# A change to a kernel

A Trainium2 kernel in raw Bass. Each change is traced through the code before it is run; then its result is given, and at the end why.

## The inputs

From the reference program:

~~~python
D_MODEL = 1024
BATCH = 1
SEQ = 256
DEPTH = 2
HG_HEADS = 4
HG_DK = 128
HG_DV = 128
HG_F = HG_HEADS * HG_DK
HG_V = HG_HEADS * HG_DV
HG_CHUNK = 64
SB_HEADS = 8
SB_DH = 64
SB_W = SB_HEADS * SB_DH
SB_BLOCK = 128
PEER_HEADS = 8
PEER_NKEYS = 128
PEER_N = PEER_NKEYS * PEER_NKEYS
PEER_DKEY = 128
PEER_TOPK = 16
PEER_TOK_BLOCK = 16
DN_ALPHA = (2.0 * DEPTH) ** 0.25
DN_BETA = (8.0 * DEPTH) ** -0.25
LN_EPS = 1e-5
RMS_EPS = 1e-6
IN_SIZES = (HG_F, HG_F, HG_V, HG_V, SB_W, SB_W, SB_W, D_MODEL, D_MODEL)
IN_WIDTH = sum(IN_SIZES)
IN_SPLITS = tuple(int(s) for s in np.cumsum(IN_SIZES)[:-1])
GRID_W = 64
CTX_LEN = 256
N_MIXERS = 2
N_HEADS = 16
N_KV_HEADS = 4
HEAD_DIM = D_MODEL // N_HEADS
GROUP = N_HEADS // N_KV_HEADS
Q_DIM = N_HEADS * HEAD_DIM
KV_DIM = N_KV_HEADS * HEAD_DIM
WINDOW = 128
BLOCK = 128
ROPE_THETA = 10000.0
ROPE_QUARTER = HEAD_DIM // 4
CONV_WIDTH = 3
D_FF = 2816
N_MOD = 9
NEG_INF = -1e30
HALF_STEP = 0.5
_drawn_inputs = setup_inputs
def setup_inputs(seed=0):
    out = dict(first_inputs(seed))
    for name, value in second_inputs(seed + 1).items():
        if name != "x":
            out[name + "_2"] = value
    return out
def setup_inputs(seed=0):
    import zlib
    import numpy as np
    out = dict(_drawn_inputs(seed))
    spreads = {}
    factors = {'b_ada': 4.563, 'lb_logits': 8.0, 'hg_norm_g': 32.316, 'attn_sink_2': 8.0}
    for name, (base, spread) in spreads.items():
        noise = np.random.default_rng([zlib.crc32(name.encode()), seed]).standard_normal(out[name].shape)
        drawn = base * np.exp(spread * noise) if base else spread * noise
        out[name] = jnp.asarray(drawn.astype(out[name].dtype))
    for name, factor in factors.items():
        out[name] = (out[name] * factor).astype(out[name].dtype)
    return out
~~~

## The kernel

This version passes the check below. Parts that the changes do not touch are left out, as marked.

~~~python
import math
from contextlib import ExitStack
import numpy as np
import concourse.bass as bass
from concourse import mybir
F32 = mybir.dt.float32
U32 = mybir.dt.uint32
F32R = mybir.dt.float32r
ALU = mybir.AluOpType
ACT = mybir.ActivationFunctionType
AX_X = mybir.AxisListType.X
P = 128
D = 1024
KC = D // P
SEQ = 256
# ... lines 16 to 21 left out
SB_HEADS = 8
SB_DH = 64
PEER_HEADS = 8
TOPK = 16
# ... lines 26 to 36 left out
ADA_FIRST = 4
BESIDE_MIXERS = (12, 10)
MOD_BESIDE = 2
LEVELS = (64, 32, 16, 8, 4, 2, 1)
STRIP = 32
# ... lines 42 to 44 left out
V_BMOD = 0
# ... lines 46 to 51 left out
        self.sem = sem
        self.base = 0
    def at(self, k):
        return self.base + k
class Steps:
    def __init__(self, eng, count):
        self.eng, self.count, self.n = eng, count, count.base
    def tick(self, ins):
        ins.then_inc(self.count.sem, 1)
        self.n += 1
        self.count.base = self.n
    def wait(self):
        self.eng.wait_ge(self.count.sem, self.n)
    def link(self, ins):
        self.tick(ins)
        self.wait()
    def loop(self, turns, per_turn, body):
        start = self.n
        with self.eng.Fori(0, turns) as i:
            self.n = start + i * per_turn
            body(i)
        self.n = self.count.base = start + turns * per_turn
# ... lines 74 to 112 left out
        self.order, self.landed_before, self.tiles = order, landed_before, 0
class WeightStream:
    SLOTS = 4
    def __init__(self, raw, hi, lo, whole, landed, hi_made, lo_made, used, whole_used):
        self.raw, self.hi, self.lo, self.whole = raw, hi, lo, whole
# ... lines 118 to 124 left out
        self.issued = 0
    def add(self, name, n, chunks, cols, source, split=True, last=None, deep=False):
# ... lines 127 to 152 left out
    def group(self, after=0):
        at = self.now + after
        return self.groups[at] if 0 <= at < len(self.groups) else None
    def split_before(self, g):
        return sum(o.n for o in self.groups if o.split and o.first < g.first)
    def whole_before(self, g):
        return sum(o.n for o in self.groups if not o.split and o.first < g.first)
# ... lines 160 to 171 left out
        at = g.starts(t, 2 * half)
# ... lines 173 to 176 left out
    def load(self, sp, g, t, j, turn):
        depth = len(g.run.order)
        slot, _ = g.place(t, j, turn)
        for half in range(2):
# ... lines 181 to 187 left out
            dst = self.part(g, t, slot, half, c0, c1).rearrange("p (c n) -> p c n", n=g.cols)
            sp.dma_start(dst, g.source(t, c0, c1)).then_inc(self.landed[2 * slot + half], 32)
# ... lines 190 to 216 left out
        self.issued = 2
# ... lines 218 to 224 left out
    def split_hi(self, act, tile, quarters=range(QUARTERS)):
# ... lines 226 to 228 left out
        before = self.groups[self.groups.index(g) - 1]
# ... lines 230 to 280 left out
        unit, at = 2 * t + c0 // 4, c0 % 4
# ... lines 282 to 287 left out
def _build(nc, ctx, a, out):
# ... lines 289 to 309 left out
    before = sb("before", [P, P])
    before_neg = sb("before_neg", [P, P])
# ... lines 312 to 325 left out
    ps = ctx.enter_context(nc.psum_tensor("ps", [P, 4, 1024], F32))
# ... lines 327 to 330 left out
    def begin_parts(name, size, dt=F32R, side_size=0):
# ... lines 332 to 334 left out
        if side_size:
            side = inner.enter_context(nc.sbuf_tensor(f"side_{name}", [P, side_size], F32))
# ... lines 337 to 347 left out
        at, out_ = 0, []
# ... lines 349 to 364 left out
    vec_step = signal("vec_step")
    act_step = signal("act_step")
# ... lines 367 to 384 left out
    turned = signal("turned")
# ... lines 386 to 389 left out
    sb_lost = signal("stick_losses_made")
    sb_summed = signal("stick_losses_summed")
    sb_left = signal("stick_rest_made")
    sb_weighed = signal("stick_weights_made")
    sb_valued = signal("stick_values_summed")
    sb_kept = signal("stick_values_kept")
# ... lines 396 to 406 left out
    summed = signal("summed")
# ... lines 408 to 443 left out
    mod_rows = signal("mod_rows")
# ... lines 445 to 483 left out
        at = MOD_BESIDE * l
# ... lines 485 to 535 left out
    with nc.Block(no_gpsimd_drain=True) as block:
# ... lines 537 to 541 left out
        def _(dve):
            dve.wait_ge(act_step.sem, act_step.base)
# ... lines 544 to 561 left out
    def project_features(pe, t, bank, x_parts, j=None, turn=None, arrive=None):
# ... lines 563 to 634 left out
    def ada_modulation(l):
        n = ADA_FIRST
        dst, bias = adacol[:, l, :], vcol[:, 0, V_BADA + 48 * l:V_BADA + 48 * (l + 1)]
# ... lines 638 to 640 left out
        with nc.Block(no_gpsimd_drain=True) as block:
            @block.sync
            def _(sp):
                weights.feed(sp)
                for dst, src in ((tri, "k_tri"), (before, "k_before"), (before_neg, "k_before_neg"),
                                 (level_mask, "k_levels")):
                    sp.dma_start(dst[:], a[src]).then_inc(late_loaded.sem, 16)
# ... lines 648 to 685 left out
            def _(dve):
                def tile(t, j, turn):
                    if j == 1:
                        for back in (1, 0):
# ... lines 690 to 692 left out
                            dve.tensor_tensor(dst[:, at], ps[:, 1 - back, 512:516], bias[:, at],
# ... lines 694 to 699 left out
    def first_features(scale, shift, full):
        def register(block):
            split_first = weights.first_tile(weights.group())
            @block.scalar
            def _(act):
                act.wait_ge(cols_ready.sem, cols_ready.at(1))
                act.wait_ge(pe_done.sem, pe_done.at(1))
                for pair in range(KC // 2):
                    for c in (2 * pair, 2 * pair + 1):
                        ins = act.activation(full[:, c, :],
                                             ps[:, 2 + c // 4, c % 4 * SEQ:(c % 4 + 1) * SEQ],
                                             ACT.Identity, bias=shift(c), scale=scol[:, c:c + 1])
# ... lines 712 to 715 left out
            def _(dve):
                v = Steps(dve, vec_step)
                dve.tensor_scalar(scol[:], scale, 1.0, None, ALU.add).then_inc(cols_ready.sem, 1)
                weights.split_lo(dve, split_first, (0,))
                for pair in range(KC // 2):
# ... lines 721 to 723 left out
                    dve.tensor_tensor(hT_lo[:, at, :], full[:, at, :], hT_hi[:, at, :].bitcast(F32),
                                      ALU.subtract).then_inc(pair_split.sem, 1)
# ... lines 726 to 741 left out
    def context_norm(scale, shift, gain, full, experts, heads):
        normed = y_tok
        with nc.Block(no_gpsimd_drain=True) as block:
# ... lines 745 to 754 left out
            def _(act):
                s_ = Steps(act, act_step)
                for t in range(TT):
                    s_.link(act.activation(normed[:, t, :], z_tok[:, t, :], ACT.Square,
                                           accum_out=stat[:, t:t + 1]))
                act.activation(stat[:, 2:4], stat[:, 0:2], ACT.Sqrt, bias=eps[:], scale=1.0 / D) \
                   .then_inc(act_ready.sem, 1)
                act.wait_ge(vec_ready.sem, vec_ready.at(1))
                for t in range(TT):
                    act.activation(normed[:, t, :], z_tok[:, t, :], ACT.Copy,
                                   scale=stat[:, 4 + t:5 + t]).then_inc(act_ready.sem, 1)
                act.wait_ge(cols_ready.sem, cols_ready.at(1))
                for t in range(TT):
                    act.wait_ge(pe_done.sem, pe_done.at(t + 1))
                    for c in range(KC):
                        act.activation(full[:, c, t * P:(t + 1) * P], ps[:, t, c * P:(c + 1) * P],
                                       ACT.Identity, bias=shift(c), scale=scol[:, c:c + 1])
            @block.vector
            def _(dve):
                dve.scalar_tensor_tensor(out=scol[:], in0=scale, scalar=1.0, in1=gain,
# ... lines 775 to 786 left out
    def broadcast_row(pe, column, unit):
        for c in range(KC):
            mm = pe.matmul(ps[:, unit, c * P:(c + 1) * P], column(c).to_broadcast([P, P]), ident[:],
                           start=True, stop=True)
        return mm
    def input_projection(l, qa, sg, km, ia, ga, qb, kb, vb, B, cleared, beside_columns, entry):
# ... lines 793 to 796 left out
        with nc.Block(no_gpsimd_drain=True) as block:
# ... lines 798 to 812 left out
            def _(act):
                for t in range(n):
                    split_ahead(act=act, tile=(t, t % 2, t // 2))
                    if t == 1:
                        product_wait(act, t)
                        act.activation(sg.rearrange("p h t -> p (h t)"), ps[:, t % 2, :], ACT.Sigmoid)
                        act.activation(km.rearrange("p h t -> p (h t)"), ps[:, t % 2, :],
                                       ACT.Sigmoid, scale=-1.0).then_inc(unit_free[t % 2].sem, 1)
                    elif t == 3:
# ... lines 822 to 825 left out
                    elif t == 5:
# ... lines 827 to 830 left out
            def _(dve):
# ... lines 832 to 840 left out
                if l:
                    renew(dve, Steps(dve, vec_step), 1)
                for t in range(n):
                    split_ahead(dve=dve, tile=(t, t % 2, t // 2))
                    if t == 0:
                        for ap in cleared:
                            dve.memset(ap, 0.0)
                        beside_columns(dve, Steps(dve, vec_step))
# ... lines 849 to 866 left out
                    else:
                        dst = flat.get(t, tokens.get(t)).rearrange("p h t -> p (h t)")
                        dve.tensor_copy(dst, ps[:, t % 2, :]).then_inc(unit_free[t % 2].sem, 1)
        forget_scaled.base += 1
        forget_logged.base += 1
        act_ready.base += 1
        units_used(n)
        weights.end()
    class StickBreaking:
        GROUPS = SB_HEADS // 2
        WIDTH = SEQ + P
        def __init__(self, qb, kb, vb, obT, Y, L, S):
            self.qb, self.kb, self.vb, self.obT = qb, kb, vb, obT
# ... lines 880 to 888 stand in the diff
                    at = slice(64 * n, 64 * n + 64)
                    mm = pe.matmul(self.bank[n][:, cols], self.kb[at, g, keys], self.qb[at, g, queries],
                                   start=True, stop=True)
            mm.then_inc(sb_scored.sem, 1)
        def sums(self, pe, g):
            pe.wait_ge(sb_lost.sem, sb_lost.at(g + 1))
            for n in range(2):
                u, L = self.bank[n], self.L
                pe.matmul(u[:, 0:SEQ], tri[:], L[:, n, 0:SEQ], start=True, stop=False)
                pe.matmul(u[:, P:SEQ], ones[:], L[:, n, SEQ:], start=False, stop=True)
                mm = pe.matmul(u[:, SEQ:], tri[:], L[:, n, SEQ:], start=True, stop=True)
# ... lines 900 to 919 stand in the diff
            act.wait_ge(sb_left.sem, sb_left.at(g + 1))
            act.activation(self.S, self.S, ACT.Exp).then_inc(sb_weighed.sem, 1)
        def losses(self, dve, v, g):
            L = self.L
# ... lines 924 to 950 stand in the diff
        def keep_gate(act, t):
# ... lines 952 to 959 stand in the diff
            def _(sp):
# ... lines 961 to 981 stand in the diff
                    for b in range(blocks):
                        mm = pe.matmul(ps[:, (n + 1) % 2, b * P:(b + 1) * P],
# ... lines 984 to 999 stand in the diff
                        b = h * TT + t
                        dst = ps[:, 1, t * 512 + h * P:t * 512 + (h + 1) * P]
                        mm = pe.matmul(dst, scores[:, b * P:(b + 1) * P], ia[:, t, h * P:(h + 1) * P],
                                       start=True, stop=(t == 0))
                        if t == 1:
                            mm = pe.matmul(dst, cross[:, h * P:(h + 1) * P],
                                           ia[:, 0, h * P:(h + 1) * P], start=False, stop=True)
                mm.then_inc(pe_done.sem, 1)
                stick.values(pe, NL // 2)
            def between(pe, pair):
                if pair == 2:
                    pe.wait_ge(vec_ready.sem, vec_ready.at(4 + NL))
                    for h in range(HG_HEADS):
                        for t in range(TT):
                            mm = pe.transpose(ps[:, 0, h * SEQ + t * P:h * SEQ + (t + 1) * P],
                                              o[:, t, h * P:(h + 1) * P], ident[:])
                    mm.then_inc(pe_done.sem, 1)
                if pair == 3:
# ... lines 1018 to 1028 stand in the diff
                act.activation(stat[:, 8:16], stat[:, 0:8], ACT.Sqrt).then_inc(act_ready.sem, 1)
                beside.keep_rows(act)
            @block.vector
            def _(dve):
                v = Steps(dve, vec_step)
                q_all = qa.rearrange("p h t -> p (h t)")
                k_all = km.rearrange("p h t -> p (h t)")
                def take(n):
                    dve.wait_ge(pe_done.sem, pe_done.at(n + 1))
                    mask = level_mask[:, n, :].unsqueeze(1).to_broadcast([P, blocks, P])
                    v.link(dve.copy_predicated(
                        scores.rearrange("p (b t) -> p b t", t=P), mask,
                        ps[:, n % 2, :].rearrange("p (b t) -> p b t", t=P)))
                for n, m in enumerate(LEVELS):
                    nb = 1024 // (2 * m)
                    def halves(ap):
                        r = ap.rearrange("p (b two m) -> p b two m", two=2, m=m)
                        return r[:, :, 0, :], r[:, :, 1, :]
                    b_lo, b_hi = halves(B)
                    e_lo, e_hi = halves(E)
                    mid = b_lo[:, :, m - 1:m].to_broadcast([P, nb, m])
# ... lines 1050 to 1060 stand in the diff
                        dve.wait_ge(pe_done.sem, pe_done.at(n + 1))
                    v.link(dve.tensor_tensor(halves(qe)[1], halves(q_all)[1], e_hi, ALU.mult))
                    dve.tensor_tensor(halves(ke)[0], halves(k_all)[0], e_lo, ALU.mult) \
                       .then_inc(vec_ready.sem, 1)
                    dve.wait_ge(vec_ready.sem, vec_ready.at(1 + n))
                    if n % 2:
                        stick.rest(dve, v, n // 2)
                tiles = [ap.rearrange("p (h t m) -> p h t m", t=TT, m=P) for ap in (B, E, qe, ke, q_all, k_all)]
                tb, te, tq, tk, tqa, tka = tiles
# ... lines 1070 to 1077 stand in the diff
                dve.tensor_tensor(tk[:, :, 0, :], tka[:, :, 0, :], te[:, :, 0, :], ALU.mult) \
                   .then_inc(vec_ready.sem, 1)
                take(NL)
                stick.rest(dve, v, NL // 2)
                dve.wait_ge(pe_done.sem, pe_done.at(NL + 2))
                dve.tensor_copy(cross[:], ps[:, 0, 0:512]).then_inc(vec_ready.sem, 1)
                dve.wait_ge(pe_done.sem, pe_done.at(NL + 3))
                o_flat = o.rearrange("p t n -> p (t n)")
                dve.tensor_copy(o_flat, ps[:, 1, :]).then_inc(outputs_kept.sem, 1)
                dve.wait_ge(outputs_kept.sem, outputs_kept.at(1))
# ... lines 1088 to 1093 left out
                dve.wait_ge(act_ready.sem, act_ready.at(2 + NL))
                v.link(dve.reciprocal(stat[:, 16:24], stat[:, 8:16]))
                o_heads = o_flat.rearrange("p (b e) -> p b e", e=P)
                dve.tensor_tensor(o_heads, o_heads,
                                  stat[:, 16:24].unsqueeze(2).to_broadcast([P, 8, P]), ALU.mult) \
                   .then_inc(vec_ready.sem, 1)
                stick.keep(dve, v, NL // 2)
                dve.wait_ge(pe_done.sem, pe_done.at(4 + NL))
                for part in range(2):
                    for h in range(HG_HEADS):
                        gain = vcol[:, 3, V_HGG + 4 * l + h:V_HGG + 4 * l + h + 1]
                        src = ps[:, 0, h * SEQ:(h + 1) * SEQ]
                        if part == 0:
                            v.tick(dve.tensor_scalar(oaT[0][:, h, :], src, gain, None, ALU.mult))
                        else:
                            dve.scalar_tensor_tensor(
                                out=oaT[1][:, h, :], in0=src, scalar=gain,
                                in1=oaT[0][:, h, :].bitcast(F32), op0=ALU.mult, op1=ALU.subtract) \
                               .then_inc(outputs_split.sem, 1)
                    if part == 0:
                        v.wait()
                weights.split_lo(dve, ahead)
                beside.add_biases(dve, v)
# ... lines 1117 to 1152 left out
        cols_ready.base += 1 + NL
        vec_ready.base += 4 + NL
        act_ready.base += 2 + NL
        pe_done.base += 4 + NL
        stick.end()
        beside.end_phase()
    def residual_norm(dve, act_, v, pieces, gate, gain, shift):
# ... lines 1160 to 1175 left out
        for t in range(TT):
            v.link(dve.tensor_scalar(x_tok[:, t, :], x_tok[:, t, :], stat[:, 2 * t:2 * t + 1],
                                     stat[:, 8 + t:9 + t], ALU.subtract, ALU.mult))
            v.link(dve.tensor_tensor(x_tok[:, t, :], x_tok[:, t, :], gain, ALU.mult))
            v.tick(dve.tensor_tensor(x_tok[:, t, :], x_tok[:, t, :], shift, ALU.add))
    def load_rows(sp, l, k):
        sp.dma_start(rows[:, 1, :], a["ln_g"][l, k:k + 1, :].to_broadcast([P, D])) \
          .then_inc(loaded.sem, 16)
        sp.dma_start(rows[:, 2, :], a["ln_b"][l, k:k + 1, :].to_broadcast([P, D])) \
          .then_inc(loaded.sem, 16)
    def merge(block, l, oaT, obT, gates):
# ... lines 1187 to 1212 left out
        def _(dve):
            v = Steps(dve, vec_step)
            def split(pair):
                at = slice(2 * pair, 2 * pair + 2)
                dve.wait_ge(merged_rounded.sem, merged_rounded.at(pair + 1))
                dve.tensor_tensor(hT_lo[:, at, :], own[:, at, :], hT_hi[:, at, :].bitcast(F32),
                                  ALU.subtract).then_inc(merged_split.sem, 1)
# ... lines 1220 to 1247 left out
    def output_projection(block, l, ready, scale, shift, full):
# ... lines 1249 to 1276 left out
        def _(act):
# ... lines 1278 to 1286 left out
            for pair in range(KC // 2):
                act.wait_ge(pair_turned.sem, pair_turned.at(pair + 1))
                for c in (2 * pair, 2 * pair + 1):
                    ins = act.activation(full[:, c, :],
                                         ps[:, 2 + c // 4, c % 4 * SEQ:(c % 4 + 1) * SEQ],
                                         ACT.Identity, bias=bcol[:, c:c + 1],
                                         scale=scol[:, c:c + 1])
                ins.then_inc(pair_modulated.sem, 1)
        @block.vector
        def _(dve):
            v = Steps(dve, vec_step)
            def residual(t, k):
# ... lines 1299 to 1305 left out
                v.tick(dve.bn_stats(stat[:, at:at + 6], x_tok[:, t, cols]))
            split_ahead(dve=dve, tile=(0, 0, 0))
            v.tick(dve.scalar_tensor_tensor(out=bcol[:], in0=scale, scalar=1.0, in1=offset,
                                            op0=ALU.add, op1=ALU.mult))
            v.link(dve.scalar_tensor_tensor(out=scol[:], in0=scale, scalar=1.0, in1=gain,
# ... lines 1311 to 1315 left out
            for t in range(TT):
# ... lines 1317 to 1321 left out
                v.wait()
# ... lines 1323 to 1328 left out
                for part in range(1 + t):
                    n = D // (1 + t)
                    cols = slice(part * n, (part + 1) * n)
                    dve.tensor_scalar(normed[:, t, cols], x_tok[:, t, cols],
                                      stat[:, 2 * t:2 * t + 1], stat[:, 8 + t:9 + t],
                                      ALU.subtract, ALU.mult).then_inc(x_normed.sem, 1)
            for pair in range(KC // 2):
# ... lines 1336 to 1338 left out
                dve.tensor_tensor(hT_lo[:, at, :], full[:, at, :], hT_hi[:, at, :].bitcast(F32),
                                  ALU.subtract).then_inc(pair_split.sem, 1)
# ... lines 1341 to 1365 left out
    def peer_queries(block, l, hf_tok, pqT, keys, keysT, sc, arrive):
# ... lines 1367 to 1421 left out
        def _(dve):
            v = Steps(dve, vec_step)
# ... lines 1424 to 1427 left out
                v.link(dve.tensor_tensor(hf_tok[:, t, :], y_tok[:, t, :], rows[:, 0, :], ALU.mult))
                v.link(dve.tensor_tensor(hf_tok[:, t, :], hf_tok[:, t, :], rows[:, 1, :], ALU.add))
        keys_loaded.base += 32
        pe_done.base += 6
        act_ready.base += 4
        weights.end()
    class SideModulation:
        HOME = STRIP - 3
        def __init__(self, conditions, targets):
            self.conditions, self.targets = conditions, targets
# ... lines 1438 to 1444 stand in the diff
            v.tick(dve.tensor_copy(self.wide[:, :, self.HOME:self.HOME + self.conditions],
                                   cond[:, :, 0:self.conditions]))
        def halves(self, pe, first, last):
            for n in range(first, min(last, 2 * self.tiles)):
                t, half = n // 2, n % 2
                if half == 0:
                    self.sections = weights.sections(pe, t, t % 2, t // 2)
                start, chunks, (part,) = next(self.sections)
                at = self.HOME - self.conditions * t
                mm = strip_products(pe, 3, start, part, chunks, self.wide[:, :, at:at + STRIP], t == 0)
                weights.section_done(mm)
        def keep_rows(self, act):
            product_wait(act, self.tiles - 1)
            act.copy(self.row, ps[:, 3, 0:512]).then_inc(mod_rows.sem, 1)
        def turn_rows(self, pe):
            pe.wait_ge(mod_rows.sem, mod_rows.at(1))
            for b in range(4):
                mm = pe.matmul(self.turned[:, b, :], self.row[:, b * P:(b + 1) * P], strip_sum[:],
                               start=True, stop=True)
            mm.then_inc(mod_turned.sem, 1)
        def add_biases(self, dve, v):
            dve.wait_ge(mod_turned.sem, mod_turned.at(1))
            first = 0
            for n, kind, dst, bias in self.targets:
                k = dst.shape[2]
                for t in range(n):
                    at = self.conditions * (first + t) + kind
                    cols = slice(4 * t, 4 * t + 4)
                    v.tick(dve.tensor_tensor(dst[:, cols, :], self.turned[:, :, at:at + k],
                                             bias[:, cols].unsqueeze(2).to_broadcast([P, 4, k]),
# ... lines 1475 to 1516 left out
    def peer_select(l, sc, best, bestf, cand, pos, p12, eq, sel, steps, bend, index, gate, experts,
                    heads):
        tall = eq[:, 0, 0:PEER_HEADS * TOPK].rearrange("p (h k) -> p h k", k=TOPK)
        def top16_pair(dve, v, one, other):
            def both(step):
                for each in (one, other):
                    v.tick(step(*each))
            def both_after(step):
                for each in (one, other):
                    dve.wait_ge(vec_step.sem, v.n - 1)
                    v.tick(step(*each))
            both(lambda values, idx, scores: dve.max(values[:, 0:8], scores))
            both_after(lambda values, idx, scores: dve.max_index(idx[:, 0:8], values[:, 0:8], scores))
            both_after(lambda values, idx, scores: dve.match_replace(scores, values[:, 0:8], scores,
                                                                    -3.0e38))
            both_after(lambda values, idx, scores: dve.max(values[:, 8:16], scores))
            both_after(lambda values, idx, scores: dve.max_index(idx[:, 8:16], values[:, 8:16],
                                                                scores))
        weights.begin(f"mod{l}")
        pairs = weights.group().n // 2
        tiles, mod_tensor, mod_scalar = modulation_programs(
            l, rows[:, 0, :].rearrange("k (u n) -> k u n", u=2))
        with nc.Block(no_gpsimd_drain=True) as block:
# ... lines 1540 to 1558 left out
            def _(dve):
                v = Steps(dve, vec_step)
# ... lines 1561 to 1567 left out
                for t in range(TT):
# ... lines 1569 to 1574 left out
                    v.wait()
                    v.link(dve.tensor_copy(bestf, pos))
                    b = best.rearrange("p (h two) k -> p h two k", two=2)
                    v.tick(dve.tensor_tensor(
                        cand[:, :, 0:TOPK],
                        b[:, :, 0, 0:1].to_broadcast([P, PEER_HEADS, TOPK]), b[:, :, 1, :], ALU.add))
                    below = [P, PEER_HEADS, TOPK - 1, 8]
                    v.link(dve.tensor_tensor(
                        cand[:, :, TOPK:CANDS].rearrange("p h (i j) -> p h i j", j=8),
                        b[:, :, 0, 1:TOPK].unsqueeze(3).to_broadcast(below),
                        b[:, :, 1, 0:8].unsqueeze(2).to_broadcast(below), ALU.add))
# ... lines 1586 to 1590 left out
                    v.wait()
# ... lines 1592 to 1603 left out
                    v.link(dve.scalar_tensor_tensor(
                        out=steps, in0=bestf, scalar=1.0 / 256,
                        in1=iota16[:].unsqueeze(1).to_broadcast([P, 2 * PEER_HEADS, TOPK]),
# ... lines 1607 to 1613 left out
                    for k in range(2):
                        v.link(dve.tensor_tensor(e4, sel[:, k].unsqueeze(3).to_broadcast(shape),
                                                 st[:, :, k, :].unsqueeze(2).to_broadcast(shape),
# ... lines 1617 to 1630 left out
                    m = stat[:, 0:8].unsqueeze(2).to_broadcast([P, PEER_HEADS, TOPK])
                    dve.tensor_tensor(top, top, m, ALU.subtract).then_inc(vec_ready.sem, 1)
# ... lines 1633 to 1637 left out
                for u in range(2):
                    dve.wait_ge(unit_free[u].sem, unit_free[u].at(1 + tiles // 2))
                dst, bias = modcol[:, l, 72 - 4 * tiles:], vcol[:, 1 + l, V_BMOD + 72 - 4 * tiles:V_BMOD + 72]
# ... lines 1641 to 1656 left out
    class Experts:
# ... lines 1658 to 1716 left out
        def use(self, dve, head, first, last, turn=0):
# ... lines 1718 to 1749 left out
        def shared_cells(self, act, q, turn, side):
# ... lines 1751 to 1756 left out
            for r in range(SHARED):
                k = r * SHARE + SHARED_AT
                act.activation(self.diagonals[:, side, r, :], ident[:], ACT.Copy,
                               scale=self.cells[:, side, k:k + 1]).then_inc(diagonal_made.sem, 1)
        def shared_rows(self, pe, q, turn, side, opens):
            t, before = q // PEER_HEADS % TT, self.tensor_before(q * TOPK)
            for r in range(SHARED):
                k = r * SHARE + SHARED_AT
                pe.wait_ge(diagonal_made.sem, turn * SHARED + diagonal_made.at(before + r + 1))
# ... lines 1766 to 1817 left out
    def close_layer(l, experts):
# ... lines 1819 to 1834 left out
        if last:
            scale, shift = mod_cols(0, 1, 0), lambda c: modcol[:, 0, c, 0:1]
        else:
            scale, shift = adacol[:, 1, 8:16], lambda c: bcol[:, c:c + 1]
        with nc.Block(no_gpsimd_drain=True) as block:
# ... lines 1840 to 1844 left out
            def _(pe):
# ... lines 1846 to 1852 left out
                for q in range(late, HEADS):
                    experts.shared_rows(pe, q, 0, (q - late) % 2,
                                        q == max(experts.helped, HEADS - PEER_HEADS))
                    if q == turned_at:
# ... lines 1857 to 1859 left out
                        mm.then_inc(turned.sem, 1)
# ... lines 1861 to 1875 left out
            def _(act):
                s_ = Steps(act, act_step)
# ... lines 1878 to 1881 left out
                def root_of_squares(t):
# ... lines 1883 to 1886 left out
                    act.activation(stat[:, 42 + t:43 + t], stat[:, 40 + t:41 + t], ACT.Sqrt,
                                   bias=eps[:], scale=1.0 / D).then_inc(x_rooted.sem, 1)
# ... lines 1889 to 1903 left out
                for q in range(late, HEADS):
# ... lines 1905 to 1912 left out
                    if q == turned_at + 2:
                        act.wait_ge(cols_ready.sem, cols_ready.at(1))
                        act.wait_ge(turned.sem, turned.at(1))
                        for c in range(KC):
                            s_.tick(modulate(0, c))
                        s_.wait()
# ... lines 1919 to 1931 left out
            def _(dve):
# ... lines 1933 to 1952 left out
                def variance(t):
# ... lines 1954 to 1956 left out
                    v.wait()
# ... lines 1958 to 2103 left out
    def token_gate_up(block, name, hff, silu, prod, entry):
# ... lines 2105 to 2128 left out
        def _(dve):
            v = Steps(dve, vec_step)
            start = v.n
            def tile(t, j, turn):
# ... lines 2133 to 2140 left out
                dve.tensor_tensor(hff[1][:, at], prod[:, j, :], hff[0][:, at].bitcast(F32),
                                  ALU.subtract).then_inc(hidden_made.sem, 1)
# ... lines 2143 to 2154 left out
    def token_norm(parts_y, scale, shift, gain, full, gate):
        normed = y_tok
        def register(block):
# ... lines 2158 to 2180 left out
            def _(act):
# ... lines 2182 to 2184 left out
                s_ = Steps(act, act_step)
                for t in range(TT):
# ... lines 2187 to 2190 left out
                    act.activation(stat[:, 10 + t:11 + t], stat[:, 8 + t:9 + t], ACT.Sqrt,
                                   bias=eps[:], scale=1.0 / D).then_inc(x_rooted.sem, 1)
# ... lines 2193 to 2203 left out
            def _(dve):
# ... lines 2205 to 2221 left out
                for pair in range(KC // 2):
# ... lines 2223 to 2225 left out
                    dve.tensor_tensor(hT_lo[:, at, :], full[:, at, :], hT_hi[:, at, :].bitcast(F32),
                                      ALU.subtract).then_inc(pair_split.sem, 1)
# ... lines 2228 to 2481 left out
        at = V_NG + (l * 6 + k) * KC
# ... lines 2483 to 2511 left out
        at = V_CW + k * KC + c
        return vcol[:, 3, at:at + 1]
    def conv_projection(h, b_gate, u, up, experts, heads):
        weights.begin("conv_z")
        with nc.Block(no_gpsimd_drain=True) as block:
# ... lines 2517 to 2526 left out
            def _(act):
                for t in range(4):
                    product_wait(act, t)
                    dst = b_gate[:, 4 * t:4 * t + 4, :] if t < 2 else u[:, 4 * (t - 2):4 * (t - 1), :]
# ... lines 2531 to 2550 left out
    def conv_taps(b_gate, up, h, experts, heads):
# ... lines 2552 to 2554 left out
        with nc.Block(no_gpsimd_drain=True) as block:
            fetching(block, experts, heads)
            @block.scalar
            def _(act):
                for c in range(KC):
                    for k in range(3):
                        ins = act.activation(diagonals[:, 3 * c + k, :], ident[:], ACT.Copy,
                                             scale=conv_tap(k, c))
# ... lines 2563 to 2588 left out
    def token_conv(block, b_gate, u, up, y, yT, entry):
# ... lines 2590 to 2633 left out
        def _(dve):
# ... lines 2635 to 2640 left out
            def mix(n):
                at = pieces[n]
                dve.wait_ge(conv_tapped.sem, conv_tapped.at(n + 1))
                for k in (1, 2):
# ... lines 2645 to 2648 left out
                    v.wait()
                dve.tensor_tensor(y[:, at, :], y[:, at, :], b_gate[:, at, :], ALU.mult) \
                   .then_inc(conv_mixed.sem, 1)
            def split(n):
                at = pieces[n]
                dve.wait_ge(conv_rounded.sem, conv_rounded.at(n + 1))
                dve.tensor_tensor(yT[1][:, at, :], y[:, at, :], yT[0][:, at, :].bitcast(F32),
                                  ALU.subtract).then_inc(conv_split.sem, 1 if n else 2)
# ... lines 2657 to 2667 left out
            v.wait()
# ... lines 2669 to 2708 left out
    def rotate(dve, v, t, heads, out_, src, cos, sin, tmp, halves=(0, 1)):
# ... lines 2710 to 2759 left out
    def copy_keys(dve, v, dst, head0, src):
# ... lines 2761 to 2767 left out
        v.wait()
    def queries_and_keys(block, qk, rot, vx, qkT, cos, sin, tmp, band, sink, entry):
# ... lines 2770 to 2789 left out
        def _(sp):
# ... lines 2791 to 2793 left out
            sp.dma_start(sink, a["attn_sink_2"].to_broadcast([P, NQ])).then_inc(loaded.sem, 16)
# ... lines 2795 to 2855 left out
    def window_attention(block, qkT, rot, rotate_late, kzT, vx, vz, s, pT, band, sink, less_sink):
# ... lines 2857 to 2860 left out
        def _(pe):
            def scores(k):
                i, t = divmod(k, 2)
                if k >= 2:
                    pe.wait_ge(expd.sem, expd.at(k - 1))
                if k == 8:
                    pe.wait_ge(heads_copied.sem, heads_copied.at(TT))
                kv = i // 2
                bank = [ps[:, t, e * 512:(e + 1) * 512] for e in range(2)]
                half = [slice(64 * e, 64 * e + 64) for e in range(2)]
                chunk = [kv // 2 + (0 if e == kv % 2 else 2) for e in range(2)]
                q = [qkT[half[e], i, t * P:(t + 1) * P] for e in range(2)]
                for e in range(2):
                    pe.matmul(bank[e][:, 256:512], q[e], kzT[half[e], chunk[e], :],
                              start=True, stop=True)
                for e in range(2):
                    pe.matmul(bank[e][:, 0:256], q[e], qkT[half[e], 8 + chunk[e], :],
                              start=True, stop=False, skip_group_check=True)
                at = (1 - t) * P
                for e in range(2):
                    mm = pe.matmul(bank[e][:, at:at + P], ident[:], band[:, t, :],
                                   start=False, stop=True, skip_group_check=True)
                mm.then_inc(scored.sem, 1)
            def turn(k):
                for e in range(2):
# ... lines 2886 to 2891 left out
                    mm.then_inc(turned.sem, 1)
            def values(k):
                i, t = divmod(k, 2)
                pe.wait_ge(copied.sem, copied.at(2 * k + 2))
                if k in (8, 12):
                    pe.wait_ge(cols_ready.sem, cols_ready.at(k // 4 - 1))
                if k == 4:
                    pe.wait_ge(heads_copied.sem, heads_copied.at(TT))
                kv = i // 2
                at = i % 4 * SEQ + t * P
                for c in range(4):
                    v = (vx if c < 2 else vz)[:, c % 2, kv * HD:(kv + 1) * HD]
                    for e in range(2):
                        mm = pe.matmul(ps[64 * e:64 * e + 64, 3, at:at + P], v, pT[:, k % 2, e, c, :],
                                       start=(c == 0), stop=(c == 3), skip_group_check=True)
                mm.then_inc(summed.sem, 1)
# ... lines 2908 to 2927 left out
        def _(act):
            def copy_turned(k):
                for e in range(2):
                    act.wait_ge(turned.sem, turned.at(2 * k + e + 1))
# ... lines 2932 to 2957 left out
        def _(dve):
# ... lines 2959 to 2979 left out
            def keep_sums(k):
                dve.wait_ge(summed.sem, summed.at(k + 1))
                pair = k // 4
                hi, lo = [o[:, 2 * pair:2 * pair + 2, :].rearrange("p c t -> p (c t)") for o in hT]
# ... lines 2984 to 3016 left out
    for l in range(DEPTH):
# ... lines 3018 to 3025 left out
        ke, scores, cross = work[:, 0:1024], work[:, 1024:2048], work[:, 2048:2560]
        at = 4 * ADA_FIRST
        own = (12 - ADA_FIRST, 0, adacol[:, l, at:48].unsqueeze(2),
               vcol[:, 0, V_BADA + 48 * l + at:V_BADA + 48 * (l + 1)])
        if l == 0:
            beside = SideModulation(1, [own, (ADA_FIRST, 0, adacol[:, 1, 0:at].unsqueeze(2),
                                              vcol[:, 0, V_BADA + 48:V_BADA + 48 + at])])
        else:
            beside = SideModulation(3, [own, (MOD_BESIDE, 1, modcol[:, 1, 0:4 * MOD_BESIDE],
# ... lines 3035 to 3042 left out
        Y, L, S = [ap[:, 0:2 * StickBreaking.WIDTH].rearrange("p (n w) -> p n w", n=2)
# ... lines 3044 to 3089 left out
    scores, qk, rot, vx, qkT, cos, sin, tmp, band, sink, less_sink, pT = carve(
# ... lines 3091 to 3143 left out
    def put(g, at, name, part=slice(None)):
# ... lines 3145 to 3183 left out
~~~

## The check

Each version is built for the chip and then run in the instruction-level simulator with its race detector on. The run must end, and the outputs must be finite and agree with the reference within bounds. A version can fail by a data race, a semaphore race, a deadlock, NaN or inf, wrong values, a read of memory that it has not written, or a refusal by the build. The simulator fills memory that was never written with NaN and refuses most reads of bytes that still belong to an earlier tile.

## Change 1, to the kernel above

~~~diff
--- before.py
+++ after.py
@@ -880,9 +880,12 @@
             self.Y, self.L, self.S = Y, L, S
             self.bank = [ps[:, 2, n * 512:n * 512 + self.WIDTH] for n in range(2)]
             self.banks = ps[:, 2, :].rearrange("p (h n) -> p h n", h=2)[:, :, 0:self.WIDTH]
+            self.summed = ps[:, 3, 512:512 + SEQ]
+        def edges(self, ap):
+            return ap.rearrange("p h (k s) -> p h k s", s=P)[:, :, 0:3:2, :]
         def scores(self, pe, g):
             if g:
-                pe.wait_ge(sb_kept.sem, sb_kept.at(g))
+                pe.wait_ge(sb_left.sem, sb_left.at(g))
             for keys, queries, cols in ((slice(0, P), slice(0, SEQ), slice(0, SEQ)),
                                         (slice(P, SEQ), slice(P, SEQ), slice(SEQ, self.WIDTH))):
                 for n in range(2):
@@ -900,20 +903,23 @@
             mm.then_inc(sb_summed.sem, 1)
         def values(self, pe, g):
             pe.wait_ge(sb_weighed.sem, sb_weighed.at(g + 1))
+            if g:
+                pe.wait_ge(sb_kept.sem, sb_kept.at(g))
             for n in range(2):
                 h = 2 * g + n
-                dst = ps[64 * n:64 * n + 64, 2, 0:SEQ]
+                dst = self.summed[64 * n:64 * n + 64, :]
                 pe.matmul(dst, self.vb[:, 0, h * 64:(h + 1) * 64], self.S[:, n, 0:SEQ],
                           start=True, stop=False, skip_group_check=True)
                 mm = pe.matmul(dst[:, P:SEQ], self.vb[:, 1, h * 64:(h + 1) * 64], self.S[:, n, SEQ:],
                                start=False, stop=True, skip_group_check=True)
             mm.then_inc(sb_valued.sem, 1)
-        def logs(self, act, g):
+        def sizes(self, act, s_, g):
             scale = 1.0 / math.sqrt(SB_DH)
-            s_ = Steps(act, act_step)
             act.wait_ge(sb_scored.sem, sb_scored.at(g + 1))
             act.activation(self.Y, self.banks, ACT.Copy, scale=scale)
-            s_.link(act.activation(self.L, self.banks, ACT.Abs, scale=scale))
+            s_.tick(act.activation(self.L, self.banks, ACT.Abs, scale=scale))
+        def logs(self, act, s_):
+            s_.wait()
             s_.link(act.activation(self.L, self.L, ACT.Exp, scale=-1.0))
             act.activation(self.L, self.L, ACT.Ln, bias=1.0).then_inc(sb_logged.sem, 1)
         def weights(self, act, g):
@@ -924,27 +930,26 @@
             dve.wait_ge(sb_logged.sem, sb_logged.at(g + 1))
             v.link(dve.scalar_tensor_tensor(out=L, in0=self.Y, scalar=0.0, in1=L,
                                             op0=ALU.max, op1=ALU.add))
-            mask = before[:].unsqueeze(1).to_broadcast([P, 2, P])
-            v.link(dve.tensor_tensor(L[:, :, 0:P], L[:, :, 0:P], mask, ALU.mult))
-            dve.tensor_tensor(L[:, :, SEQ:], L[:, :, SEQ:], mask, ALU.mult).then_inc(sb_lost.sem, 1)
+            mask = before[:].unsqueeze(1).unsqueeze(1).to_broadcast([P, 2, 2, P])
+            dve.tensor_tensor(self.edges(L), self.edges(L), mask, ALU.mult).then_inc(sb_lost.sem, 1)
         def rest(self, dve, v, g):
             S = self.S
             dve.wait_ge(sb_summed.sem, sb_summed.at(g + 1))
             v.link(dve.tensor_tensor(S, self.Y, self.banks, ALU.subtract))
-            neg = before_neg[:].unsqueeze(1).to_broadcast([P, 2, P])
-            v.link(dve.tensor_tensor(S[:, :, 0:P], S[:, :, 0:P], neg, ALU.add))
-            dve.tensor_tensor(S[:, :, SEQ:], S[:, :, SEQ:], neg, ALU.add).then_inc(sb_left.sem, 1)
+            neg = before_neg[:].unsqueeze(1).unsqueeze(1).to_broadcast([P, 2, 2, P])
+            dve.tensor_tensor(self.edges(S), self.edges(S), neg, ALU.add).then_inc(sb_left.sem, 1)
         def keep(self, dve, v, g):
             dve.wait_ge(sb_valued.sem, sb_valued.at(g + 1))
             hi, lo = [o[:, g, :] for o in self.obT]
-            v.link(dve.tensor_copy(hi, ps[:, 2, 0:SEQ]))
-            dve.tensor_tensor(lo, ps[:, 2, 0:SEQ], hi.bitcast(F32), ALU.subtract) \
+            v.link(dve.tensor_copy(hi, self.summed))
+            dve.tensor_tensor(lo, self.summed, hi.bitcast(F32), ALU.subtract) \
                .then_inc(sb_kept.sem, 1)
         def end(self):
             for signal_ in (sb_scored, sb_logged, sb_lost, sb_summed, sb_left, sb_weighed, sb_valued,
                             sb_kept):
                 signal_.base += self.GROUPS
-    BESIDE_LEVELS = ((2, 3, 3, 3, 3, 3, 3, 2, 2), (2, 2, 3, 2, 3, 2, 3, 2, 1))
+    BESIDE_VALUES = ((2, 3, 3, 3), (2, 3, 3, 3))
+    BESIDE_LEVELS = ((2, 1, 2, 1, 2, 1, 2, 2), (2, 1, 1, 1, 1, 0, 1, 2))
     def mixers(l, qa, sg, km, ia, ga, oaT, tmp, beside, stick, gates):
         B, E, qe, ke, scores, cross, o, sq = tmp
         blocks = HG_HEADS * TT
@@ -952,8 +957,7 @@
             g = gates[:, t * 4:(t + 1) * 4, :].rearrange("p b t -> p (b t)")
             act.activation(g, ps[:, (t + 1) % 2, :], ACT.Sigmoid).then_inc(unit_free[(t + 1) % 2].sem, 1)
         NL = len(LEVELS)
-        turns = [sum(BESIDE_LEVELS[l][:n]) for n in range(NL + 3)]
-        assert turns[-1] == 2 * beside.tiles
+        assert sum(BESIDE_VALUES[l]) + sum(BESIDE_LEVELS[l]) == 2 * beside.tiles
         ahead = weights.first_tile(weights.named(f"gates{l}"))
         with nc.Block(no_gpsimd_drain=True) as block:
             @block.sync
@@ -961,21 +965,25 @@
                 beside.feed(sp)
             @block.tensor
             def _(pe):
+                issued = [0]
+                def fill(n):
+                    beside.halves(pe, issued[0], issued[0] + n)
+                    issued[0] += n
                 def stick_step(n):
                     g = n // 2
-                    if n % 2 == 0:
-                        if g:
-                            stick.scores(pe, g)
-                    else:
+                    if n % 2:
                         stick.sums(pe, g)
+                        return
+                    stick.scores(pe, g)
+                    if g:
+                        stick.values(pe, g - 1)
+                    fill(BESIDE_VALUES[l][g])
                 for h in range(HG_HEADS):
                     for t in range(TT):
                         b = h * TT + t
                         mm = pe.matmul(ps[:, 0, b * P:(b + 1) * P], km[:, h, t * P:(t + 1) * P],
                                        qa[:, h, t * P:(t + 1) * P], start=True, stop=True)
                 mm.then_inc(pe_done.sem, 1)
-                stick.scores(pe, 0)
-                beside.halves(pe, 0, turns[1])
                 for n in range(NL):
                     stick_step(n)
                     pe.wait_ge(vec_ready.sem, vec_ready.at(1 + n))
@@ -984,16 +992,14 @@
                                        ke[:, b * P:(b + 1) * P], qe[:, b * P:(b + 1) * P],
                                        start=True, stop=True)
                     mm.then_inc(pe_done.sem, 1)
-                    beside.halves(pe, turns[n + 1], turns[n + 2])
-                    if n % 2:
-                        stick.values(pe, n // 2)
+                    fill(BESIDE_LEVELS[l][n])
                 stick_step(NL)
                 pe.wait_ge(vec_ready.sem, vec_ready.at(1 + NL))
                 for h in range(HG_HEADS):
                     mm = pe.matmul(ps[:, 0, h * P:(h + 1) * P], ke[:, 2 * h * P:(2 * h + 1) * P],
                                    qe[:, (2 * h + 1) * P:(2 * h + 2) * P], start=True, stop=True)
                 mm.then_inc(pe_done.sem, 1)
-                beside.halves(pe, turns[NL + 1], turns[NL + 2])
+                fill(BESIDE_LEVELS[l][NL])
                 pe.wait_ge(vec_ready.sem, vec_ready.at(2 + NL))
                 for t in range(TT):
                     for h in range(HG_HEADS):
@@ -1018,11 +1024,14 @@
                     beside.turn_rows(pe)
             @block.scalar
             def _(act):
+                s_ = Steps(act, act_step)
                 for n in range(NL + 1):
+                    if n % 2 == 0:
+                        stick.sizes(act, s_, n // 2)
                     act.wait_ge(cols_ready.sem, cols_ready.at(1 + n))
                     act.activation(E[:], E[:], ACT.Exp).then_inc(act_ready.sem, 1)
                     if n % 2 == 0:
-                        stick.logs(act, n // 2)
+                        stick.logs(act, s_)
                     else:
                         stick.weights(act, n // 2)
                 act.wait_ge(vec_ready.sem, vec_ready.at(3 + NL))
@@ -1050,11 +1059,11 @@
                     v.tick(dve.tensor_tensor(e_hi, b_hi, mid, ALU.subtract))
                     v.wait()
                     dve.tensor_tensor(e_lo, mid, b_lo, ALU.subtract).then_inc(cols_ready.sem, 1)
+                    if n % 2:
+                        stick.losses(dve, v, n // 2)
                     if n >= 1:
                         take(n - 1)
-                    if n % 2:
-                        stick.losses(dve, v, n // 2)
-                    elif n:
+                    if n and n % 2 == 0:
                         stick.keep(dve, v, n // 2 - 1)
                     dve.wait_ge(act_ready.sem, act_ready.at(1 + n))
                     if n >= 1:
@@ -1070,8 +1079,8 @@
                 v.link(dve.tensor_copy(te[:, :, 1, :], tb[:, :, 1, :]))
                 dve.tensor_tensor(te[:, :, 0, :], tb[:, :, 0, P - 1:P].to_broadcast([P, HG_HEADS, P]),
                                   tb[:, :, 0, :], ALU.subtract).then_inc(cols_ready.sem, 1)
+                stick.losses(dve, v, NL // 2)
                 take(NL - 1)
-                stick.losses(dve, v, NL // 2)
                 dve.wait_ge(act_ready.sem, act_ready.at(1 + NL))
                 dve.wait_ge(pe_done.sem, pe_done.at(NL + 1))
                 v.link(dve.tensor_tensor(tq[:, :, 1, :], tqa[:, :, 1, :], te[:, :, 1, :], ALU.mult))
@@ -1438,7 +1447,7 @@
             self.tiles = sum(n for n, _, _, _ in targets)
             self.wide = side[:, 0:2 * STRIP * KC].rearrange("p (c n) -> p c n", c=KC)
             self.row = side[:, 2 * STRIP * KC:2 * STRIP * KC + 512]
-            self.turned = ps[:, 3, 512:512 + 4 * STRIP].rearrange("p (b n) -> p b n", n=STRIP)
+            self.turned = ps[:, 3, 512 + SEQ:512 + SEQ + 4 * STRIP].rearrange("p (b n) -> p b n", n=STRIP)
             assert self.tiles * conditions <= STRIP
         def spread(self, dve, v):
             v.link(dve.memset(self.wide, 0.0))
~~~

### Trace

1. Hunks in order.
 - StickBreaking init and `scores`: adds `summed = ps[:, 3, 512:768]` (bank 7) and `edges`; the `scores` wait moves from `sb_kept` to `sb_left`.
 - `values` waits `sb_kept.at(g)` and writes `summed`. `logs` splits into `sizes` and `logs`, sharing one `Steps`.
 - `losses`, `rest`: two masked ops become one over `edges`. `keep` reads `summed`.
 - BESIDE tables: new `BESIDE_VALUES`, shorter `BESIDE_LEVELS`; `turns` is replaced by an assert.
 - PE: `fill`; `scores(g)`, `values(g-1)` and a fill on even steps.
 - ACT: `sizes` before the E `Exp`. DVE: `losses` before `take`, twice.
 - `turned` moves to `ps[:, 3, 768:896]`, also bank 7.

2. Counts. Values rows sum to 11. Level rows sum to 13 and 9. Totals are 24 and 20, matching 2*12 and 2*10 from `BESIDE_MIXERS = (12, 10)`. `NL` is 7, so level indices run 0..7 and g runs 0..3; both tuples fit. `issued` reaches exactly 24 or 20.

3. Is `edges` legal? WIDTH is 384, so (k s) with s=128 gives k=3, and 0:3:2 picks columns 0:128 and 256:384, the blocks formerly masked separately. The operand is [128, 2, 2, 128] with steps 384, 256, 1. The mask has two zero steps. Three free dims on `tensor_tensor` already occur in the `cand` addition with `below = [P, PEER_HEADS, TOPK - 1, 8]`. All operands are SBUF and start at partition 0, so no quadrant mismatch arises. The preceding `v.link` orders the whole-L or whole-S write before the in-place op. Values are the same as before.

4. Overwriting banks 4 and 5: `scores(g)` needs their readers finished. `rest(g-1)` reads `self.banks` under `v.link`, and only the following addition increments `sb_left`; thus `sb_left.at(g)` covers the read. ACT's reads in `sizes(g)` precede `sums(g)`: `logs` does `s_.wait()` on the Abs tick, then `sb_logged`, `losses`, `sb_lost`, `sums`. The Copy into Y sits ahead of Abs on a strict FIFO engine, and two later waited ACT steps separate it from `sb_logged`.

5. Y, L, S reuse. `sizes(1)` waits `sb_scored.at(2)`; `scores(1)` waited `sb_left.at(1)`, so `rest(0)` has read Y and, before that, `sb_summed` proved `sums(0)` had read L. S is read by `values(0)` later than before: is it overwritten by `rest(1)`? DVE runs `keep(0)` at n=2, which waits `sb_valued.at(1)`, before `rest(1)` at n=3. Closed. For g=3, `keep(2)` at n=6 precedes the final `rest`.

6. Deadlock, first trips. PE: initial products (pe_done 1), `scores(0)`, fill 2, wait vec_ready 1. ACT: `sizes(0)`, cols_ready 1, Exp, `logs`. DVE n=0 gets act_ready 1 and posts vec_ready 1. PE then does level 0, fills, and `sums(0)` waits `sb_lost` 1. DVE n=1 posts cols_ready 2, `losses(0)` needs `sb_logged` 1, which ACT posts at n=0; `take(0)` needs pe_done 1. ACT n=1 does Exp and waits `sb_left` 1. DVE gets act_ready 2 and pe_done 2, posts vec_ready 2, then `rest(0)` needs `sb_summed` 1, already issuable. No cycle.

7. Middle and last trips. PE n=2: `scores(1)` needs `sb_left` 1; `values(0)` needs `sb_weighed` 1, posted by ACT n=1 before `sizes(1)`. DVE n=2 posts cols_ready 3, then `keep(0)` needs `sb_valued` 1, issued before PE waits vec_ready 3. ACT n=2 needs `sb_scored` 2, which needs `sb_left` 1 and, earlier on PE, vec_ready 2. At n=4, `values(1)` needs `sb_kept` 1 from n=2. At n=6, `values(2)` needs `sb_kept` 2 from n=4. The trailing `values(3)` needs `sb_kept` 3, posted by `keep(2)` at DVE n=6. No cycle.

8. ACT `Steps`: each g makes one tick and one link, two increments as before, and `tick` stores `count.base`, so later `Steps` start correctly. The only ACT step between the Abs tick and its wait increments `act_ready`, another semaphore.

9. `losses` before `take`: does a late `take(n-1)` let PE overwrite its unit? Level n writes unit (n+1)%2, the same one, but PE waits vec_ready 1+n, posted after `take(n-1)`. Closed.

10. Accumulation in bank 7. For each n, `start=True` covers 64 partitions, i.e. two quadrants, and 256 columns; the second matmul adds to columns 128:256 only. The PSUM page scopes the clear to the bank and written quadrants, so n=1 does not disturb n=0. Side products accumulate in columns 0:512 of unit 3, bank 6, as `keep_rows` reads; their flags are separate. `turn_rows` comes after every `values` on PE, and clearing bits leaves the summed data in place.

11. Reader against writer in bank 7. `values(g)` against `keep(g-1)` is ordered by `sb_kept`. What of `turn_rows` against `keep(3)`? DVE posts vec_ready 4+NL, then `stick.keep(dve, v, NL // 2)` reads 512:768. PE at pair 2 waits vec_ready 4+NL, makes eight transposes, and at pair 3 `turn_rows` waits only `mod_rows`, which comes from ACT. No printed semaphore carries `keep(3)` to that write. The bytes, 512:768 and 768:896, are disjoint, but the bank is one, and the Trainium skill's PSUM page calls simultaneous access by two engines a collision even on disjoint columns.

12. Do the two meet in time? After the post, `keep(3)` finds `sb_valued` 4 long since met and takes two PSUM-sourced ops of 256 columns, about (120+256)/0.96 = 392 ns each, plus one semaphore hop. PE in the same interval performs eight fp32 transposes and whatever separates pair 2 from pair 3 before `turn_rows`. The caller of `between` is left out (lines 1117 to 1152), so any further wait there is unseen. On the visible costs the reads probably finish first. Whether the detector asks for an ordered pair per bank, or only for an overlap in bytes or time, decides this one.

13. Remaining readers: `add_biases` uses the relocated `self.turned` and waits `mod_turned`. `keep` writes the same `obT` slices. `summed` is written over all 128 partitions by n=0,1 before `sb_valued`. No uninitialised read.

14. Weighing: waits, counts, reuse and operands close. The riskiest new access is `turn_rows` writing bank 7 next to `keep(3)`'s read; disjoint columns and the transposes after `pe.wait_ge(vec_ready.sem, vec_ready.at(4 + NL))` separate them in bytes and probably in time, though without a printed semaphore. The forecast is a pass, with a bank conflict as the main alternative.

Verdict before the run: it passes the check (chance of passing: 62 in 100).

### Result

The version failed with a data race.

~~~text
PsumBankConflict: PSUM bank conflict (core 0): PE WRITE(ps) and the earlier DVE READ(ps) both use PSUM bank 7, partitions 0-31, and nothing orders them: the earlier instruction is DVE instruction #157 and engine PE is only synchronized with DVE instructions through #155.
Prior Instruction I-1664 : DVE TensorTensor wait:S[vec_step]>=51 out=[dt.float32r@parts_layer0_set+3840:[[4096, 128], [1, 256]]] in=[dt.float32@ps_set+3584:[[4096, 128], [1, 256]], dt.float32@parts_layer0_set+2816:[[4096, 128], [1, 256]]] op=AluOpType.subtract  update:S[stick_values_kept]++1
Current Instruction I-1786 :  PE Matmult wait:S[mod_rows]>=5 out=[dt.float32@ps_set+3840:[[4096, 128], [1, 32]]] in=[dt.float32@columns_set+656:[[688, 128], [1, 32]], dt.float32@side_layer0_set+512:[[1024, 128], [1, 128]]] start_tensor_calc=True stop_tensor_calc=True tile_size=(128, 128) tile_position=(0, 0) 
~~~

## Trying a fix

Step 11 found it: the prior read at ps_set+3584 is the subtraction of `keep(3)`, DVE #157, the PE write at +3840 is `turn_rows`, and PE is synchronized only through #155. The reader's last increment, `sb_kept` 4, must be waited for before `turn_rows`.

~~~diff
--- before.py
+++ after.py
@@ -1022,4 +1022,5 @@
                     mm.then_inc(pe_done.sem, 1)
                 if pair == 3:
+                    pe.wait_ge(sb_kept.sem, sb_kept.at(stick.GROUPS))
                     beside.turn_rows(pe)
             @block.scalar
~~~

`GROUPS` is 4, so the wait needs the increment on the last subtraction of `keep(3)`, and program order and its `v.link` cover the copy before it. `values(3)` is issued well before pair 3 and `keep(3)` needs nothing later from PE, so no cycle arises. The base moves only in `stick.end()`. What remains is a fault hidden later, in layer 1 or in left-out users of bank 7; that risk looks small. Chance of passing: 88 in 100.

The patched version passed the check.

The run confirms that with the wait on the fourth `sb_kept` increment both layers finish without a race or deadlock and the values agree; the patched version was not run on a chip. The wait orders the two bank 7 accesses themselves, so it cures the fault. It gives up the overlap with `keep(3)` of `turn_rows` and of what PE issues behind it; the rest of the change stays. The printed code shows no second place to mend.

## Why change 1 failed

The deciding rule, on the Trainium skill's PSUM page, is that two engines are kept apart by bank and quadrant, disjoint columns included. Before the change `keep` read `ps[:, 2, 0:SEQ]` in bank 4 while `turned` lay in bank 7, so no wait was needed. A chip raises `PSUM_COLLISION` and can return wrong reads if the two overlap in time; whether they would overlap here is not run.

The trace in hindsight. Step 11 found the exact pair and wrote that "No printed semaphore carries `keep(3)` to that write". Step 12 then lost it: "On the visible costs the reads probably finish first". An estimate of about 392 ns per operation was set against eight transposes, as if likely timing were an order. It also left open whether the detector needs an overlap in bytes or time; the PSUM page cited in step 11 had already given the rule, to guard by bank and quadrant and not by address.

Step 14 repeats the error. The wait it quotes, for `vec_ready.at(4 + NL)`, counts the multiply issued ahead of `keep(3)`, so it orders neither read. The patched version leaves that wait as it is and adds one that counts the reads. The trace named no other fault, and the run showed none.

To carry over. When a change moves a PSUM buffer into a bank already used by another, pair the accesses of the two that come from different engines and share a quadrant, and for each pair name the semaphore increment that follows the earlier access and the wait that holds the later one behind it; disjoint columns and estimated times are not an order.
